# A change to a kernel

A Trainium2 kernel in raw Bass. Each change is traced through the code before it is run; then its result is given, and at the end why.

## The inputs

From the reference program:

~~~python
D_MODEL = 1024
BATCH = 1
SEQ = 256
DEPTH = 2
CHUNK = 64
N_MIXERS = 2
D_FF = 2816
PLE_DIM = 256
S5_GROUP = 16
S5_GROUPS = D_MODEL // S5_GROUP
S5_STATE = 64
SB_HEAD_DIM = 64
SB_HEADS = D_MODEL // SB_HEAD_DIM
Q_BLOCK = 128
N_A = (DEPTH + 1) // 2
N_B = DEPTH // 2
EPS = 1e-6
DT_MIN = 1e-3
DT_MAX = 1e-1
kernel_name = 'hybrid_s5_stickbreaking_macaron'
_drawn_inputs = setup_inputs
def setup_inputs(seed: int = 0) -> dict:
    key = jax.random.key(seed)
    ks = jax.random.split(key, 32)
    f32 = jnp.float32
    nrm = lambda k, shape, s: jax.random.normal(k, shape, f32) * s
    gain = lambda k, shape: 1.0 + 0.02 * jax.random.normal(k, shape, f32)
    d_in = D_MODEL ** -0.5
    a_im0 = math.pi * jnp.arange(S5_STATE, dtype=f32)
    return {
        'x': jax.random.normal(ks[0], (BATCH, SEQ, D_MODEL), f32),
        'p': jax.random.normal(ks[1], (DEPTH, BATCH, SEQ, PLE_DIM), f32),
        'ffn1_norm': gain(ks[2], (DEPTH, D_MODEL)),
        'ffn1_w1': nrm(ks[3], (DEPTH, D_MODEL, D_FF), d_in),
        'ffn1_w3': nrm(ks[4], (DEPTH, D_MODEL, D_FF), d_in),
        'ffn1_w2': nrm(ks[5], (DEPTH, D_FF, D_MODEL), D_FF ** -0.5),
        'mix_norm': gain(ks[6], (DEPTH, D_MODEL)),
        'ffn2_norm': gain(ks[7], (DEPTH, D_MODEL)),
        'ffn2_w1': nrm(ks[8], (DEPTH, D_MODEL, D_FF), d_in),
        'ffn2_w3': nrm(ks[9], (DEPTH, D_MODEL, D_FF), d_in),
        'ffn2_w2': nrm(ks[10], (DEPTH, D_FF, D_MODEL), D_FF ** -0.5),
        'ple_norm': gain(ks[11], (DEPTH, D_MODEL)),
        'ple_proj': nrm(ks[12], (DEPTH, PLE_DIM, D_MODEL), PLE_DIM ** -0.5),
        'ple_gate': nrm(ks[13], (DEPTH, D_MODEL, D_MODEL), d_in),
        's5_w_in': nrm(ks[14], (N_A, D_MODEL, D_MODEL), d_in),
        's5_a_re': -0.5 + 0.01 * jax.random.normal(ks[15], (N_A, S5_GROUPS, S5_STATE), f32),
        's5_a_im': a_im0 + 0.01 * jax.random.normal(ks[16], (N_A, S5_GROUPS, S5_STATE), f32),
        's5_log_dt': jax.random.uniform(ks[17], (N_A, S5_GROUPS), f32,
                                        math.log(DT_MIN), math.log(DT_MAX)),
        's5_b_re': nrm(ks[18], (N_A, S5_GROUPS, S5_STATE, S5_GROUP), (2 * S5_GROUP) ** -0.5),
        's5_b_im': nrm(ks[19], (N_A, S5_GROUPS, S5_STATE, S5_GROUP), (2 * S5_GROUP) ** -0.5),
        's5_c_re': nrm(ks[20], (N_A, S5_GROUPS, S5_GROUP, S5_STATE), S5_STATE ** -0.5),
        's5_c_im': nrm(ks[21], (N_A, S5_GROUPS, S5_GROUP, S5_STATE), S5_STATE ** -0.5),
        's5_d': jax.random.normal(ks[22], (N_A, D_MODEL), f32),
        's5_w_glu': nrm(ks[23], (N_A, D_MODEL, 2 * D_MODEL), d_in),
        'sb_w_qkv': nrm(ks[24], (N_B, D_MODEL, 3 * D_MODEL), d_in),
        'sb_w_o': nrm(ks[25], (N_B, D_MODEL, D_MODEL), d_in),
        'final_norm': gain(ks[26], (D_MODEL,)),
    }
def setup_inputs(seed=0):
    import zlib
    import numpy as np
    out = dict(_drawn_inputs(seed))
    spreads = {}
    factors = {'ffn1_norm': 5.244,
     'mix_norm': 12.838,
     'ffn2_norm': 6.251,
     'ple_norm': 64.0,
     's5_a_re': 64.0,
     's5_b_re': 3.119,
     's5_b_im': 3.188,
     's5_c_re': 3.149,
     's5_c_im': 3.158,
     'final_norm': 7.837}
    for name, (base, spread) in spreads.items():
        noise = np.random.default_rng([zlib.crc32(name.encode()), seed]).standard_normal(out[name].shape)
        drawn = base * np.exp(spread * noise) if base else spread * noise
        out[name] = __import__('jax').numpy.asarray(drawn.astype(out[name].dtype))
    for name, factor in factors.items():
        out[name] = (out[name] * factor).astype(out[name].dtype)
    return out
~~~

## The kernel

This version passes the check below. Parts that the changes do not touch are left out, as marked.

~~~python
from contextlib import ExitStack
import concourse.bass as bass
from concourse import mybir
F32 = mybir.dt.float32
F32R = mybir.dt.float32r
BF16 = mybir.dt.bfloat16
ALU = mybir.AluOpType
ACT = mybir.ActivationFunctionType
P = 128
EPS = 1e-6
HALF = [0, 0, 1, 0, 1, 0, 1, 0, 1, 0]
TURN = 6.28125, 0.0019354820251464844, -1.7484556e-07
ROUND = 12582912.0
class Stage:
    def __init__(self, kind, layer, index, first_chunk, operand, ffn, gates, ples):
        self.kind, self.layer = kind, layer
# ... lines 17 to 26 left out
def plan(kinds):
    stages, n, u, f, e, q = [], 0, 0, 0, 0, 0
    for index, (kind, layer) in enumerate(kinds):
# ... lines 30 to 35 left out
def hybrid_trunk(nc, x, p, ffn1_norm, ffn1_w1, ffn1_w3, ffn1_w2, mix_norm, ffn2_norm, ffn2_w1, ffn2_w3, ffn2_w2,
                 ple_norm, ple_proj, ple_gate, s5_w_in, s5_a_re, s5_a_im, s5_log_dt, s5_b_re, s5_b_im,
                 s5_c_re, s5_c_im, s5_d, s5_w_glu, sb_w_qkv, sb_w_o, final_norm, out, kinds=KINDS):
    _, T, D = x.shape
    DFF = ffn1_w1.shape[2]
    KD = D // P
    TB = T // P
    NG = DFF // 256
    NB = KD // 2
    RING = 3
    stages, n_chunks = plan(kinds)
# ... lines 47 to 49 left out
    H, S = s5_b_re.shape[3], s5_b_re.shape[2]
    NQ = D // (2 * H)
    TAU, NC = 4, T // 4
# ... lines 53 to 58 left out
    with ExitStack() as ctx:
# ... lines 60 to 70 left out
        def sem(name):
            return ctx.enter_context(nc.semaphore(name))
# ... lines 73 to 75 left out
        xT = sb("xT", [P, KD, T])
# ... lines 77 to 85 left out
        gain_rows = sb("gain_rows", [9 * KD, P])
        gain = sb("gain", [P, 9 * KD])
# ... lines 88 to 103 left out
        ident = sb("ident", [P, P])
# ... lines 105 to 110 left out
        w_state_out = sb("w_state_out", [P, 2, NQ, TAU + 1, 2, H])
# ... lines 112 to 122 left out
        tmp = sb("tmp", [P, 2, NQ * 32], at=spot["decay"])
        small = sb("small", [P, 32, NQ], at=spot["p_hi"])
# ... lines 125 to 136 left out
        pairs = [ctx.enter_context(nc.psum_tensor(f"acc{b}", [P, 2, 2, T], F32)) for b in range(NB // 2)]
        acc = [pairs[b // 2][:, b % 2] for b in range(NB)]
        bank = [ctx.enter_context(nc.psum_tensor(f"bank{b}", [P, 2, T], F32)) for b in range(2)]
        stat = ctx.enter_context(nc.psum_tensor("stat", [P, 512], F32))
        misc = ctx.enter_context(nc.psum_tensor("misc", [P, 512], F32))
# ... lines 142 to 148 stand in the diff
        p_landed = sem("p_landed")
        p_turned = sem("p_turned")
# ... lines 151 to 154 left out
        s5_turned, small_ready = sem("s5_turned"), sem("small_ready")
        c_landed, b_landed = sem("c_landed"), sem("b_landed")
        c_turned, c_ready = sem("c_turned"), sem("c_ready")
        angle_ready, lam_squared, inverse_ready = sem("angle_ready"), sem("lam_squared"), sem("inverse_ready")
        phasors_ready = sem("phasors_ready")
        pool_step = sem("pool_step")
        weights_ready = sem("weights_ready")
        dense_ready, halves_placed = sem("dense_ready"), sem("halves_placed")
        state_zeroed, state_first = sem("state_zeroed"), sem("state_first")
# ... lines 164 to 179 left out
        gain_turned = sem("gain_turned")
        gain_ready = sem("gain_ready")
        acc_done = sem("acc_done")
        x_new = sem("x_new")
# ... lines 184 to 228 left out
        def x_bank(g):
            return [acc[1].rearrange("p a t -> p (a t)"), acc[2].rearrange("p a t -> p (a t)")] if g == NB - 1 else \
                [acc[3].rearrange("p a t -> p (a t)"), misc[:, :]]
        y_bank = [stat, acc[0].rearrange("p a t -> p (a t)"), stat, misc]
        def c_half(b, i, e):
            t = acc[b].rearrange("p a t -> p (a t)").rearrange("p (q e h) -> p q e h", e=2, h=H)
            return c_in[S * e:S * e + S, i, 16 * b:16 * b + 16, :], t[S * i:S * i + S, :, e, :]
# ... lines 236 to 242 stand in the diff
        def block_rows(b, c):
            return within[b].rearrange("p (i c) x -> p i c x", c=4)[:, :, c, :]
# ... lines 245 to 249 left out
        out_bank = [bank[0], bank[1], stat.rearrange("p (k t) -> p k t", k=2), misc.rearrange("p (k t) -> p k t", k=2)]
        ple_bank = [acc[2], acc[0], acc[1], acc[2]]
        proj_bank = [bank[0], bank[1], misc.rearrange("p (k t) -> p k t", k=2), acc[3]]
        val_bank = [[t.rearrange("p a t -> p (a t)") for t in pair] for pair in ((bank[0], bank[1]), (acc[2], acc[3]))]
# ... lines 254 to 258 left out
        def _(sp):
# ... lines 260 to 273 left out
            def load_b(i):
                src = (s5_b_re, s5_b_im)[i][0].rearrange("(q e) p h -> (e p) q h", e=2)
                sp.dma_start(b_in[:, i], src).then_inc(b_landed, 16)
# ... lines 277 to 365 left out
        def _(pool):
            pool.memset(ident[:, :], 0.0).then_inc(ident_zeroed, 1)
# ... lines 368 to 374 left out
            def norm(v):
# ... lines 376 to 380 left out
                pool.tensor_tensor(square_sum[:, :, :], squares[:, 0], squares[:, 1], ALU.add).then_inc(sq, 2)
                for b in range(2, last):
                    pool.wait_ge(sq, 4 * v + b)
                    pool.wait_ge(squared, 4 * v + b + 1)
                    pool.tensor_tensor(square_sum[:, :, :], square_sum[:, :, :], squares[:, b % 2], ALU.add)\
                        .then_inc(sq, 1)
                pool.wait_ge(sq, 4 * v + last)
# ... lines 388 to 397 stand in the diff
            pool.memset(ident_b[:, :], 0.0).then_inc(masks_made, 1)
            pool.memset(masked_b[:, :], 0.0).then_inc(masks_made, 1)
# ... lines 400 to 414 left out
            def link(ins):
                links[0] += 1
                ins.then_inc(pool_step, 1)
                pool.wait_ge(pool_step, links[0])
            def tt(o, a, b, op=ALU.mult):
                link(pool.tensor_tensor(o, a, b, op))
            def ts(o, a, m, b):
# ... lines 422 to 442 stand in the diff
                    link(pool.tensor_tensor(skip[r], ident[r, r].unsqueeze(1).broadcast_to([32, KD, 32]),
                                            small[r, 3, 0:KD].unsqueeze(2).broadcast_to([32, KD, 32]), ALU.mult))
# ... lines 445 to 454 stand in the diff
                    tt(o_re, x, y, ALU.subtract)
                    tt(x, a_re, b_im)
                    tt(y, a_im, b_re)
                    tt(o_im, x, y, ALU.add)
# ... lines 459 to 467 stand in the diff
                tt(sm(t0), sm(decay_log), sm(lam_re))
                tt(sm(t1), a_im[1], sm(lam_im))
                tt(sm(fr), sm(t0), sm(t1), ALU.add)
# ... lines 471 to 483 stand in the diff
                def dense_table(i, p_re, p_im, values, signs):
                    p_re, p_im = over(p_re, H), over(p_im, H)
                    for part, op in enumerate(signs):
                        tt(xy[0], p_re, values[:, part])
                        tt(xy[1], p_im, values[:, 1 - part])
                        if part == 0 and i >= 2:
                            pool.wait_ge(halves_placed, 2 * i - 2)
# ... lines 491 to 496 stand in the diff
                for j in range(1, TAU + 1):
# ... lines 498 to 503 stand in the diff
                for _ in range(2):
                    tt(sm(mag), sm(mag), sm(mag))
                e_re, e_im = sm(E), sm(E + 1)
                product(e_re, e_im, sm(cos), sm(sin), sm(cos), sm(sin), sm(t0), sm(t1))
                product(sm(fr), sm(fi), e_re, e_im, e_re, e_im, sm(t0), sm(t1))
                link(pool.memset(turn_cos[:, :, 0:1], 1.0))
                link(pool.memset(turn_sin[:, :, 0:1], 0.0))
                n, cur, new = 1, (sm(fr), sm(fi)), (e_re, e_im)
                def doubled():
                    xn = [tmp[:, i, 0:NQ * n].rearrange("p (q c) -> p q c", c=n) for i in range(2)]
                    product(turn_cos[:, :, n:2 * n], turn_sin[:, :, n:2 * n], turn_cos[:, :, 0:n], turn_sin[:, :, 0:n],
                            over(cur[0], n), over(cur[1], n), *xn)
                while n < NC:
                    doubled()
                    if 2 * n < NC:
                        product(*new, *cur, *cur, sm(t0), sm(t1))
                    cur, new, n = new, cur, 2 * n
# ... lines 521 to 527 stand in the diff
                    s5_parameters()
                if st.kind == "attn":
                    attention()
        @block.scalar
# ... lines 532 to 538 stand in the diff
                act.wait_ge(raw_landed[slot], uses * 16)
                if not isinstance(n, int) or n >= RING:
                    act.wait_ge(pe_done, n - (RING - 1))
                act.activation(w_hi[:, slot, 0:width], raw[:, slot, 0:width], ACT.Copy).then_inc(hi_done, 1)
# ... lines 543 to 545 left out
            def high_parts(v, u, b):
                act.wait_ge(x_new, 4 * v + b + 1)
                for k in (2 * b, 2 * b + 1):
                    act.activation(op_hi[:, HALF[u], k, :], xT[:, k, :], ACT.Copy,
                                   scale=gain_col(stages[v], k)).then_inc(op_hi_done, 1)
            def square(v, b):
                act.wait_ge(x_new, 4 * v + b + 1)
                if b >= 2 or v > 0:
                    act.wait_ge(squares_used, 4 * v + 2 * (b >= 2))
                act.activation(squares[:, b % 2], xT[:, 2 * b:2 * b + 2, :], ACT.Square).then_inc(squared, 1)
# ... lines 556 to 560 left out
            def ffn(st, nxt):
# ... lines 562 to 567 left out
                def do_g_hi(g, half):
                    act.wait_ge(prod_done, base + g + 1)
                    act.activation(g_hi[:, half], prod[:, :, :], ACT.Copy).then_inc(g_hi_done, 1)
                split(n0 + 3)
# ... lines 572 to 577 stand in the diff
                def part(n, j, g):
                    m = n0 + j - 2
                    if nxt.kind == "s5" and isinstance(n, int):
                        take_turned(n + j - 3 - n0)
                    split_hi(n + j, m % RING, g * 2 + (m // RING + 1))
                    if nxt.kind == "s5" and isinstance(n, int):
# ... lines 584 to 591 stand in the diff
                            zero_state(1)
                        if (g, j) == (4, 2):
                            first_state()
# ... lines 595 to 620 left out
            def ffn_in_two(st, nxt):
                n0, base = st.n0, NG * st.f
                def copy_low(h, n):
                    act.wait_ge(pe_done, n)
                    act.activation(low_part[:, h], pairs[h][:, :, 1, :], ACT.Copy).then_inc(low_copied, 1)
                for g in range(NG):
# ... lines 627 to 642 left out
                    act.activation(g_all[:, 2 * g:2 * g + 2, 0, :], prod[:, :, :], ACT.Copy).then_inc(g_hi_done, 1)
# ... lines 644 to 672 left out
            def s5_in():
                act.wait_ge(s5_landed, 16 * 4)
                act.activation(s5_rows[:, 2, :].rearrange("q (e p) -> q e p", e=2),
                               dt_rows[:, :].unsqueeze(2).broadcast_to([NQ, 2, S]), ACT.Copy).then_inc(rows_spread, 1)
            def s5_take():
                act.wait_ge(s5_turned, 1)
                act.activation(small[:, 2, :], misc[:, P + NQ * 2:P + NQ * 3], ACT.Exp).then_inc(small_ready, 1)
                act.activation(small[:, 0:2, :].rearrange("p i q -> p (i q)"), misc[:, P:P + 2 * NQ], ACT.Copy)\
                    .then_inc(small_ready, 1)
                act.activation(small[:, 3, 0:KD], misc[:, P + NQ * 3:P + NQ * 3 + KD], ACT.Copy).then_inc(small_ready, 1)
            def c_take(b):
# ... lines 684 to 688 left out
                ins.then_inc(c_ready, 1)
            def zero_state(i):
                half = w_state_out[:, 1, 16 * i:16 * i + 16].rearrange("p q t e h -> p (q t e h)")
                act.activation(half.rearrange("p (n c) -> p n c", c=P), zeros_b[:, :].unsqueeze(1).broadcast_to([P, 20, P]),
                               ACT.Copy).then_inc(state_zeroed, 1)
            def first_state():
                act.wait_ge(state_zeroed, 4)
                act.wait_ge(c_ready, 2)
                for e in range(2):
                    r = slice(64 * e, 64 * e + 64)
                    for part in range(2):
                        act.activation(w_state_out[r, part, :, 0, e, :], c_in[r, part], ACT.Copy).then_inc(state_first, 1)
            def place_halves(i):
                act.wait_ge(dense_ready, 2 * i + 2)
                for e in range(2):
                    r = slice(64 * e, 64 * e + 64)
                    o = w_in_state[r, :, :, i, e, :] if i < TAU else w_state_out[r, :, :, i - TAU + 1, e, :]
                    act.activation(o, dense[r, i % 2].rearrange("p i (q h) -> p i q h", h=H), ACT.Copy).then_inc(halves_placed, 1)
            def s5_phasors():
                act.wait_ge(angle_ready, 1)
                act.activation(small[:, 6, :], small[:, 4, :], ACT.Exp).then_inc(phasors_ready, 1)
                act.activation(small[:, 8, :], small[:, 5, :], ACT.Sin).then_inc(phasors_ready, 1)
                act.activation(small[:, 7, :], small[:, 5, :], ACT.Abs).then_inc(rows_spread, 1)
                act.wait_ge(rows_spread, 2)
                act.activation(small[:, 7, :], small[:, 7, :], ACT.Sin, scale=-1.0, bias=half_pi[:, 0:1])\
                    .then_inc(phasors_ready, 1)
            def s5_blocks(c):
# ... lines 716 to 721 left out
                for quad in (2, 3):
                    r = slice(32 * quad, 32 * quad + 32)
                    act.activation(o[r, :, 32 * quad:P], o[0:32, :, 0:P - 32 * quad], ACT.Copy).then_inc(block_taken, 1)
            def take_turned(c):
# ... lines 726 to 730 left out
                act.activation(w_in_state[:, s % 2, 4 * i:4 * i + 4].rearrange("p q t e h -> p (q t e h)"), stat[:, :],
                               ACT.Copy).then_inc(turned_taken, 1)
            def s5(st, nxt):
                n0, zu = st.n0, st.u + 1
                def place(j):
                    act.wait_ge(u_turned, j + 1)
                    act.activation(u_steps[:, 8 * j:8 * j + 8, :].rearrange("p q c -> p (q c)"),
                                   bank[j % 2].rearrange("p a t -> p (a t)"), ACT.Copy).then_inc(u_placed, 1)
# ... lines 739 to 766 left out
            def attention(st, nxt):
# ... lines 768 to 781 left out
                def rounded_drop(h):
# ... lines 783 to 785 left out
                    act.activation(drop_both[:, h % DEPTH, 0], drop[:, h % DEPTH], ACT.Copy).then_inc(drop_hi_done, 1)
# ... lines 787 to 800 left out
                for s in range(STEPS):
# ... lines 802 to 808 left out
                    else:
# ... lines 810 to 815 left out
                        if s >= 3:
                            j = (s - 3) // 2
                            act.wait_ge(o_done, 2 * j + 2)
                            act.activation(op_hi[:, HALF[o_set], j, :], o_bank, ACT.Copy).then_inc(op_hi_done, 1)
                for j in range(NB):
                    split(n0 + 31 + j)
                    prep(nxt.v, nxt.u, [j])
# ... lines 823 to 834 stand in the diff
            if any(o.kind == "s5" for o in stages):
                s5_in()
# ... lines 837 to 839 left out
            for st, nxt in zip(stages, stages[1:] + [None]):
                if st.kind[:3] == "ffn":
                    (ffn_in_two if st.v else ffn)(st, nxt)
                if st.kind == "s5":
                    s5(st, nxt)
# ... lines 845 to 856 left out
        def _(dve):
            def split_lo(n, slot, width=1024):
                dve.wait_ge(hi_done, n + 1)
                dve.tensor_tensor(w_lo[:, slot, 0:width], raw[:, slot, 0:width], w_hi[:, slot, 0:width].bitcast(F32),
                                  ALU.subtract).then_inc(lo_done, 1)
# ... lines 862 to 873 left out
            def stat_mean(v):
                dve.wait_ge(sum_col, v + 1)
                dve.tensor_scalar(mean_sq[:, :], stat[:, 0:TB], 1.0 / D, EPS, ALU.mult, ALU.add).then_inc(mean_ready, 1)
# ... lines 877 to 884 left out
            def residual_from_acc(v, u, f, n):
                dve.wait_ge(x_new, 4 * v)
                for b in range(NB):
                    dve.wait_ge(acc_done, NB * f + b + 1)
                    dve.scalar_tensor_tensor(out=xT[:, 2 * b:2 * b + 2, :], in0=acc[b][:, :, :], scalar=0.5,
                                             in1=xT[:, 2 * b:2 * b + 2, :], op0=ALU.mult, op1=ALU.add)\
                                                 .then_inc(x_new, 1)
# ... lines 892 to 897 left out
            def link(ins, wait=True):
                links[0] += 1
# ... lines 900 to 908 stand in the diff
                def take_a(n, g):
                    dve.wait_ge(pe_done, n + 1)
                    if st.f or not isinstance(g, int) or g:
                        dve.wait_ge(silu_done, base + g)
                    dve.tensor_tensor(a_n[:, :, :], bank[0][:, :, :], r_bc, ALU.mult).then_inc(a_taken, 1)
                def take_b(n, g):
                    dve.wait_ge(pe_done, n + 1)
                    dve.tensor_tensor(b_n[:, :, :], bank[1][:, :, :], r_bc, ALU.mult).then_inc(b_taken, 1)
# ... lines 917 to 920 left out
                    dve.tensor_tensor(prod[:, :, :], silu[:, :, :], b_n[:, :, :], ALU.mult).then_inc(prod_done, 1)
                def do_g_lo(g, half):
                    dve.wait_ge(g_hi_done, base + g + 1)
# ... lines 924 to 939 stand in the diff
                        s5_blocks(n + j - 3 - n0)
                def group(g):
# ... lines 942 to 964 left out
            def ffn_in_two(st, nxt):
# ... lines 966 to 968 left out
                def sum_a(g):
# ... lines 970 to 972 left out
                    dve.tensor_tensor(a_n[:, :, :], pairs[0][:, :, 0, :], low_part[:, 0], ALU.add).then_inc(a_taken, 1)
                def norm_a(g):
                    dve.wait_ge(a_taken, base + g + 1)
                    dve.tensor_tensor(a_n[:, :, :], a_n[:, :, :], r_bc, ALU.mult).then_inc(a_normed, 1)
                def take_b(g):
                    dve.wait_ge(pe_done, n0 + 4 * g + 4)
                    dve.wait_ge(low_copied, copied + 2 * g + 2)
                    dve.tensor_tensor(b_n[:, :, :], pairs[1][:, :, 0, :], low_part[:, 1], ALU.add).then_inc(b_taken, 1)
# ... lines 981 to 983 left out
                    dve.tensor_tensor(prod[:, :, :], silu[:, :, :], b_n[:, :, :], ALU.mult).then_inc(prod_done, 1)
                def low_g(g):
                    dve.wait_ge(g_hi_done, base + g + 1)
                    dve.tensor_tensor(g_all[:, 2 * g:2 * g + 2, 1, :], prod[:, :, :], g_all[:, 2 * g:2 * g + 2, 0, :].bitcast(F32),
                                      ALU.subtract).then_inc(g_lo_done, 1)
                def residual(j):
# ... lines 990 to 992 left out
                    dve.tensor_tensor(b_n[:, :, :], y[:, :, 0, :], low_part[:, j % 2], ALU.add).then_inc(down_summed, 1)
# ... lines 994 to 997 left out
                    dve.wait_ge(x_new, 4 * nxt.v)
                    dve.tensor_tensor(xj, xj, b_n[:, :, :], ALU.add).then_inc(x_new, 1)
# ... lines 1000 to 1030 left out
            def p_low(q):
                dve.wait_ge(p_hi_done, q + 1)
                dve.tensor_tensor(p_lo[:, :, :], misc[:, :].rearrange("p (k t) -> p k t", k=2), p_hi[:, :, :].bitcast(F32),
                                  ALU.subtract).then_inc(p_lo_done, 1)
            def ple(st, nxt):
# ... lines 1036 to 1044 left out
                for j in range(NB):
# ... lines 1046 to 1048 left out
                    dve.tensor_tensor(a_n[:, :, :], ple_bank[j][:, :, :], r_bc, ALU.mult).then_inc(gate_taken, 1)
# ... lines 1050 to 1052 left out
                    dve.tensor_tensor(b_n[:, :, :], proj_bank[j][:, :, :], silu[:, :, :], ALU.mult).then_inc(gated, 1)
# ... lines 1054 to 1083 left out
            def s5(st, nxt):
# ... lines 1085 to 1091 left out
                A, B, C, E = (t.rearrange("p a t -> p (a t)") for t in (a_n, b_n, silu, prod))
# ... lines 1093 to 1105 left out
                def turn_back(g):
# ... lines 1107 to 1113 left out
                    link(dve.tensor_tensor(A, x_re, cos, ALU.mult), wait=False)
                    link(dve.tensor_tensor(B, x_im, sin, ALU.mult), wait=False)
                    link(dve.tensor_tensor(C, x_im, cos, ALU.mult), wait=False)
                    link(dve.tensor_tensor(E, x_re, sin, ALU.mult))
                    link(dve.tensor_tensor(A, A, B, ALU.add), wait=False)
                    dve.tensor_tensor(C, C, E, ALU.subtract).then_inc(x_back, 1)
                def scan(g):
                    cos, sin, fall = tables(g)
                    dve.wait_ge(dve_step, links[0])
                    dve.tensor_tensor_scan(B, fall, A, 0.0, ALU.mult, ALU.add).then_inc(scanned, 1)
                    dve.wait_ge(x_back, g + 1)
                    dve.tensor_tensor_scan(E, fall, C, 0.0, ALU.mult, ALU.add).then_inc(scanned, 1)
                    dve.wait_ge(scanned, 2 * g + 2)
                    link(dve.tensor_tensor(A, B, cos, ALU.mult), wait=False)
# ... lines 1128 to 1130 left out
                    dve.tensor_tensor(s_re, A, C, ALU.subtract).then_inc(state_re, 1)
                    dve.wait_ge(state_re, g + 1)
                    link(dve.tensor_tensor(A, B, sin, ALU.mult), wait=False)
                    link(dve.tensor_tensor(C, E, cos, ALU.mult))
                    dve.tensor_tensor(s_im, A, C, ALU.add).then_inc(state_im, 1)
                for i in range(24):
# ... lines 1137 to 1141 left out
                    if i >= 8:
                        which, j, half = GLU[i - 8]
                        if half and which == OUT:
# ... lines 1145 to 1149 left out
                            dve.tensor_tensor(b_n[:, :, :], y[:, :, :], silu[:, :, :], ALU.mult).then_inc(gated, 1)
                            dve.wait_ge(gated, st.e + j + 1)
                            dve.wait_ge(x_new, 4 * v)
                            xj = xT[:, 2 * j:2 * j + 2, :]
                            dve.tensor_tensor(xj, xj, b_n[:, :, :], ALU.add).then_inc(x_new, 1)
                split(n0 + 26)
                op_low(v, u, NB - 1)
            def attention(st, nxt):
# ... lines 1158 to 1167 left out
                def take_out(j):
                    xj = xT[:, 2 * j:2 * j + 2, :]
                    dve.wait_ge(x_new, 4 * nxt.v)
                    dve.tensor_tensor(xj, xj, out_bank[j][:, :, :], ALU.add).then_inc(x_new, 1)
# ... lines 1172 to 1185 left out
                def low_drop(h):
                    dve.wait_ge(drop_hi_done, h + 1)
                    dve.tensor_tensor(drop_both[:, h % DEPTH, 1], drop[:, h % DEPTH],
                                      drop_both[:, h % DEPTH, 0].bitcast(F32), ALU.subtract).then_inc(drop_lo_done, 1)
                def drop_of(h):
# ... lines 1191 to 1193 left out
                    dve.scalar_tensor_tensor(out=drop[:, h % DEPTH], in0=z_bank[h % Z_BANKS][:, 0:HW], scalar=0.0,
                                             in1=z_log[:, h % DEPTH], op0=ALU.max, op1=ALU.add).then_inc(drop_done, 1)
                for s in range(STEPS):
# ... lines 1197 to 1204 left out
                    else:
# ... lines 1206 to 1209 left out
                        if s >= 3:
                            j = (s - 3) // 2
                            dve.wait_ge(op_hi_done, KD * o_set + j + 1)
                            dve.tensor_tensor(op_lo[:, HALF[o_set], j, :], o_bank, op_hi[:, HALF[o_set], j, :].bitcast(F32),
                                              ALU.subtract).then_inc(op_lo_done, 1)
                for j in range(NB):
                    dve.wait_ge(pe_done, n0 + 29 + j)
# ... lines 1217 to 1228 stand in the diff
            op_low(0, 0, 3)
            split(2)
            for st, nxt in zip(stages, stages[1:] + [None]):
                if st.kind[:3] == "ffn":
                    (ffn_in_two if st.v else ffn)(st, nxt)
                if st.kind == "s5":
                    s5(st, nxt)
# ... lines 1236 to 1239 left out
                if st.kind == "final":
                    stat_mean(st.v)
                    dve.wait_ge(r_ready, st.v + 1)
                    for tb in range(TB):
                        for j in range(NB // 2):
                            dve.wait_ge(out_turned, j + 1)
                            dve.tensor_scalar(rows_in[:, tb, 256 * j:256 * j + 256], acc[j][:, tb, :], r_col[:, tb:tb + 1],
                                              None, ALU.mult).then_inc(out_rows[0], 1)
        @block.tensor
        def _(pe):
# ... lines 1250 to 1294 left out
            def ple(st):
                n0, u = st.n0, st.u
                pe.wait_ge(p_lo_done, st.q + 1)
                for early in (True, False):
                    for kt in range(2):
                        if early:
                            pe.wait_ge(lo_done, n0 + kt + 1)
                        else:
                            pe.wait_ge(x_new, 4 * st.v + 4)
# ... lines 1304 to 1314 left out
            def s5_turn():
# ... lines 1316 to 1319 left out
                pe.transpose(misc[:, P + NQ * 3:P + NQ * 3 + KD], s5_rows[0:KD, 3, :], ident[0:KD, 0:KD]).then_inc(s5_turned, 1)
# ... lines 1321 to 1353 left out
            def s5(st):
# ... lines 1355 to 1441 left out
            def exponent(h):
                zb = z_bank[h % Z_BANKS]
                pe.wait_ge(drop_lo_done, h + 1)
                def add(o, a, b):
# ... lines 1446 to 1541 left out
            def wide(h, m, wh, wl, x, first, last):
# ... lines 1543 to 1545 left out
            def ffn_in_two(st, nxt):
# ... lines 1547 to 1561 left out
                pe.wait_ge(x_new, 4 * v + 2)
                for g in range(NG):
# ... lines 1564 to 1568 left out
                    if g == 0:
                        pe.wait_ge(x_new, 4 * v + 4)
# ... lines 1571 to 1581 left out
                for j in range(NB):
# ... lines 1583 to 1587 left out
                    for c in range(6):
# ... lines 1589 to 1591 left out
                        for kk in kks:
# ... lines 1593 to 1595 left out
                            for m in range(2):
                                cols = slice((kk * 2 + m) * P, (kk * 2 + m + 1) * P)
                                mm = wide(h, m, w_hi[:, n % RING, cols], w_lo[:, n % RING, cols], g_all[:, f], f == 0,
                                          f == 2 * NG - 1)
# ... lines 1600 to 1606 stand in the diff
                                          p_rows[:, tb, kt * P:(kt + 1) * P], ident[:, :])
                mm.then_inc(p_turned, 1)
            def ffn(st, nxt):
# ... lines 1610 to 1627 left out
                if st.v:
                    pe.wait_ge(x_new, 4 * v)
# ... lines 1630 to 1632 left out
                    pe.wait_ge(gate_ready, st.e - 3)
                up(n0, n0, 0, ready=False, hooks={7: s5_turn} if nxt.kind == "s5" else {})
# ... lines 1635 to 1641 stand in the diff
                                              p_rows[:, tb, kt * P:(kt + 1) * P], ident[:, :])
                    mm.then_inc(p_turned, 1)
# ... lines 1644 to 1650 left out
                def whole(g, first=False):
# ... lines 1652 to 1656 left out
                    if first:
                        pe.wait_ge(c_ready, 2)
# ... lines 1659 to 1672 left out
                    if m % 2:
                        mm.then_inc(acc_done, 1)
# ... lines 1675 to 1689 stand in the diff
                    (ffn_in_two if st.v else ffn)(st, nxt)
                if st.kind == "s5":
                    s5(st)
# ... lines 1693 to 1729 left out
~~~

## The check

Each version is built for the chip and then run in the instruction-level simulator with its race detector on. The run must end, and the outputs must be finite and agree with the reference within bounds. A version can fail by a data race, a semaphore race, a deadlock, NaN or inf, wrong values, a read of memory that it has not written, or a refusal by the build. The simulator fills memory that was never written with NaN and refuses most reads of bytes that still belong to an earlier tile. The race detector takes semaphore waits and drains, with what follows from them, as order. Queue order serves between TensorE's matmuls and transposes, except in the row-tile case below; on another engine it does not order a compute instruction's write after an earlier compute instruction's read, whatever the distance. It also counts as data races, when nothing orders them, two engines on one PSUM bank and 32-partition quadrant, reads included; two matmuls from different row tiles of one tiling mode into one bank and quadrant; and two Pool instructions in which different Q7 cores both read or both write the same 16 partitions, the cores being counted from each operand's start partition. A wait on an engine's compute instruction covers its earlier compute instructions. Most reads of SBUF or PSUM bytes last written under another tensor's name are refused, padding included.

## Change 1, to the kernel above

~~~diff
--- before.py
+++ after.py
@@ -142,7 +142,7 @@
         raw_landed = [sem(f"raw_landed{s}") for s in range(RING)]
         hi_done, lo_done, pe_done = sem("hi_done"), sem("lo_done"), sem("pe_done")
         rows_landed = sem("rows_landed")
-        gains_landed = sem("gains_landed")
+        first_gain_landed, gains_landed = sem("first_gain_landed"), sem("gains_landed")
         consts_ready = sem("consts_ready")
         ident_zeroed = sem("ident_zeroed")
         x_turned = sem("x_turned")
@@ -236,7 +236,7 @@
         z_set = [o.u + 1 for o in stages if o.kind == "s5"]
         def peeled(nxt):
             return 3 if nxt.kind == "s5" else 1
-        HALVES_AT = [(3, 3), (3, 6), (4, 4), (5, 2), (5, 5), (6, 4), (7, 2), (7, 6)]
+        HALVES_AT = [(2, 5), (3, 2), (3, 6), (4, 4), (5, 2), (5, 6), (6, 4), (7, 2)]
         def block_at(c):
             i = c - (CHUNKS["ffn1"] - 4 - NQ // 2 + 1)
             return i if 0 <= i < NQ // 2 else None
@@ -388,10 +388,6 @@
                 pool.tensor_tensor(square_sum[:, 0], square_sum[:, 0], square_sum[:, 1], ALU.add).then_inc(sum_ready, 1)
                 pool.wait_ge(mean_ready, v + 1)
                 pool.tensor_tensor(r_col[:, :], mean_sq[:, :], minus_half[:, :], ALU.pow).then_inc(r_ready, 1)
-                if v == 0 and any(o.kind == "s5" for o in stages):
-                    s5_angles()
-                    s5_skip()
-                    pool.memset(w_state_out[:, 0, NQ // 2:], 0.0).then_inc(state_zeroed, 1)
             pool.wait_ge(consts_ready, 5)
             pool.memset(minus_tri[:, :].bitcast(F32), -1.0).then_inc(masks_made, 1)
             pool.memset(minus_ones[:, :].bitcast(F32), -1.0).then_inc(masks_made, 1)
@@ -422,21 +418,6 @@
                 link(pool.tensor_scalar(o, a, m, b, ALU.mult, ALU.add))
             def sm(i):
                 return small[:, i, :]
-            def s5_angles():
-                lam_re, lam_im, dt, decay_log, angle, t0, t1, t2 = (sm(i) for i in (0, 1, 2, 4, 5, 11, 12, 13))
-                pool.wait_ge(small_ready, 3)
-                link(pool.tensor_scalar(lam_re, lam_re, -1e-4, None, ALU.min))
-                tt(t1, lam_re, lam_re)
-                tt(t2, lam_im, lam_im)
-                pool.tensor_tensor(t2, t1, t2, ALU.add).then_inc(lam_squared, 1)
-                tt(angle, lam_im, dt)
-                tt(decay_log, lam_re, dt)
-                ts(t0, angle, 1.0 / (2 * 3.141592653589793), ROUND)
-                link(pool.tensor_scalar(t0, t0, -ROUND, None, ALU.add))
-                for part in TURN:
-                    link(pool.tensor_scalar(t1, t0, -part, None, ALU.mult))
-                    tt(angle, angle, t1, ALU.add)
-                pool.tensor_scalar(angle, angle, 3.1415925, -3.1415925, ALU.min, ALU.max).then_inc(angle_ready, 1)
             def s5_skip():
                 for quad in range(4):
                     r = slice(32 * quad, 32 * quad + 32)
@@ -445,10 +426,7 @@
             def s5_parameters():
                 lam_re, lam_im, dt, skip_col, decay_log, angle, mag, cos, sin, fr, fi, t0, t1, t2 = range(14)
                 A, F, E = 14, 22, 0
-                pool.wait_ge(inverse_ready, 1)
                 pool.wait_ge(phasors_ready, 3)
-                pool.wait_ge(b_landed, 16 * 2)
-                pool.wait_ge(c_ready, 2)
                 def product(o_re, o_im, a_re, a_im, b_re, b_im, x, y):
                     tt(x, a_re, b_re)
                     tt(y, a_im, b_im)
@@ -459,9 +437,20 @@
                 a_re = [None] + [sm(A + j) for j in range(4)]
                 a_im = [None] + [sm(A + 4 + j) for j in range(4)]
                 f_re, f_im = [sm(F + j) for j in range(4)], [sm(F + 4 + j) for j in range(4)]
-                wide = [tmp[:, i, 0:3 * NQ].rearrange("p (j q) -> p j q", j=3) for i in range(2)]
-                def alike(x, n):
-                    return x.unsqueeze(1).broadcast_to([P, n, NQ])
+                a_all = small[:, A:A + 8, :].rearrange("p (i j) q -> p i j q", i=2)
+                f_all = small[:, F:F + 8, :].rearrange("p (i j) q -> p i j q", i=2)
+                def complex_product(o, a, b_re, b_im, xy):
+                    x, y = xy
+                    tt(x, a, b_re)
+                    tt(y, a, b_im)
+                    tt(o[:, 0], x[:, 0], y[:, 1], ALU.subtract)
+                    tt(o[:, 1], x[:, 1], y[:, 0], ALU.add)
+                def scratch_of(n):
+                    xy = [tmp[:, i, 0:2 * n * NQ].rearrange("p (i j q) -> p i j q", i=2, j=n) for i in range(2)]
+                    return xy if n > 1 else [t[:, :, 0, :] for t in xy]
+                def alike(x, n=1):
+                    return x.unsqueeze(1).broadcast_to([P, 2, NQ]) if n == 1 else \
+                        x.unsqueeze(1).unsqueeze(1).broadcast_to([P, 2, n, NQ])
                 tt(a_re[1], sm(mag), sm(cos))
                 tt(a_im[1], sm(mag), sm(sin))
                 link(pool.tensor_scalar(sm(decay_log), a_re[1], -1.0, None, ALU.add))
@@ -471,13 +460,12 @@
                 tt(sm(t0), a_im[1], sm(lam_re))
                 tt(sm(t1), sm(decay_log), sm(lam_im))
                 tt(sm(fi), sm(t0), sm(t1), ALU.subtract)
+                pool.wait_ge(inverse_ready, 1)
                 tt(f_re[0], sm(fr), sm(t2))
                 tt(f_im[0], sm(fi), sm(t2))
-                product(a_re[2], a_im[2], a_re[1], a_im[1], a_re[1], a_im[1], sm(t0), sm(t1))
-                product(small[:, A + 2:A + 4, :], small[:, A + 6:A + 8, :], small[:, A:A + 2, :], small[:, A + 4:A + 6, :],
-                        alike(a_re[2], 2), alike(a_im[2], 2), *(x[:, 0:2] for x in wide))
-                product(small[:, F + 1:F + 4, :], small[:, F + 5:F + 8, :], small[:, A:A + 3, :], small[:, A + 4:A + 7, :],
-                        alike(f_re[0], 3), alike(f_im[0], 3), *wide)
+                complex_product(a_all[:, :, 1, :], a_all[:, :, 0, :], alike(a_re[1]), alike(a_im[1]), scratch_of(1))
+                complex_product(a_all[:, :, 2:4, :], a_all[:, :, 0:2, :], alike(a_re[2], 2), alike(a_im[2], 2), scratch_of(2))
+                complex_product(f_all[:, :, 1:4, :], a_all[:, :, 0:3, :], alike(f_re[0], 3), alike(f_im[0], 3), scratch_of(3))
                 def over(x, n):
                     return x.unsqueeze(2).broadcast_to([P, NQ, n])
                 xy = [tmp[:, i, 0:NQ * H].rearrange("p (q h) -> p q h", h=H) for i in range(2)]
@@ -491,6 +479,8 @@
                         o = dense[:, i % 2, part].rearrange("p (q h) -> p q h", h=H)
                         pool.tensor_tensor(o, xy[0], xy[1], op).then_inc(dense_ready, 1)
                         pool.wait_ge(dense_ready, 2 * i + part + 1)
+                pool.wait_ge(b_landed, 16 * 2)
+                pool.wait_ge(c_ready, 2)
                 for tau in range(TAU):
                     dense_table(tau, f_re[TAU - 1 - tau], f_im[TAU - 1 - tau], b_in, (ALU.subtract, ALU.add))
                 pool.wait_ge(state_zeroed, 4)
@@ -498,6 +488,7 @@
                     if j == TAU:
                         pool.memset(within[0][:, :, :], 0.0).then_inc(weights_ready, 1)
                     dense_table(TAU + j - 1, a_re[j], a_im[j], c_in, (ALU.add, ALU.subtract))
+                s5_skip()
                 pool.wait_ge(state_first, 4)
                 pool.memset(within[1][:, :, :], 0.0).then_inc(weights_ready, 1)
                 pool.wait_ge(halves_placed, 2 * 2 * TAU)
@@ -521,7 +512,8 @@
                 ts(decay[:, :, :], over(sm(mag), NC), 1.0, 0.0)
                 pool.memset(decay[:, :, 0:1], 0.0).then_inc(turns_ready, 1)
             link(pool.memset(w_in_state[:, :, :, :, :, :], 0.0))
-            pool.memset(w_state_out[:, 0, 0:NQ // 2], 0.0).then_inc(state_zeroed, 1)
+            for i in range(2):
+                pool.memset(w_state_out[:, 0, 16 * i:16 * i + 16], 0.0).then_inc(state_zeroed, 1)
             for st in stages:
                 norm(st.v)
                 if st.v == 0 and any(o.kind == "s5" for o in stages):
@@ -532,7 +524,7 @@
         def _(act):
             for i, src in enumerate(norms):
                 act.dma_start(gain_rows[2 * i * KD:2 * (i + 1) * KD, :], src.rearrange("l (k p) -> (l k) p", p=P))\
-                    .then_inc(gains_landed, 16)
+                    .then_inc(gains_landed if i else first_gain_landed, 16)
             act.dma_start(gain_rows[8 * KD:9 * KD, :], final_norm.rearrange("(k p) -> k p", p=P))\
                 .then_inc(gains_landed, 16)
             def split_hi(n, slot, uses, width=1024):
@@ -572,6 +564,7 @@
                 s5_take()
                 split(n0 + 4)
                 c_take(0)
+                s5_phasors()
                 split(n0 + 5)
                 c_take(1)
                 do_silu(0)
@@ -584,8 +577,6 @@
                         s5_blocks(n + j - 3 - n0)
                         if (g, j) in HALVES_AT:
                             place_halves(HALVES_AT.index((g, j)))
-                        if (g, j) == (1, 4):
-                            s5_phasors()
                         if (g, j) == (2, 3):
                             zero_state(0)
                         if (g, j) == (2, 6):
@@ -823,12 +814,17 @@
             act.preload_act_table_set("exp_and_others")
             split(0)
             act.wait_ge(gain_turned, 1)
-            act.activation(gain[:, :], misc[:, 0:9 * KD], ACT.Copy).then_inc(gain_ready, 1)
+            act.activation(gain[:, 0:KD], misc[:, 0:KD], ACT.Copy).then_inc(gain_ready, 1)
             act.wait_ge(gain_ready, 1)
             high_parts(0, 0, 0)
             high_parts(0, 0, 1)
             split(1)
+            act.wait_ge(x_turned, 4)
+            act.wait_ge(x_new, 3)
+            act.activation(xT[:, 6:8, :], acc[3][:, :, :], ACT.Copy).then_inc(x_new, 1)
             high_parts(0, 0, 2)
+            act.wait_ge(gain_turned, 2)
+            act.activation(gain[:, KD:9 * KD], misc[:, KD:9 * KD], ACT.Copy).then_inc(gain_ready, 1)
             high_parts(0, 0, 3)
             square(0, 0)
             square(0, 1)
@@ -900,9 +896,25 @@
                 ins.then_inc(dve_step, 1)
                 if wait:
                     dve.wait_ge(dve_step, links[0])
+            lam_re, lam_im, dt, decay_log, angle, t0, t1, t2 = (small[:, i, :] for i in (0, 1, 2, 4, 5, 11, 12, 13))
+            def s5_angles():
+                dve.wait_ge(small_ready, 3)
+                link(dve.tensor_tensor(angle, lam_im, dt, ALU.mult), wait=False)
+                link(dve.tensor_scalar(lam_re, lam_re, -1e-4, None, ALU.min))
+                link(dve.tensor_scalar(t0, angle, 1.0 / (2 * 3.141592653589793), ROUND, ALU.mult, ALU.add), wait=False)
+                link(dve.tensor_tensor(decay_log, lam_re, dt, ALU.mult))
+                link(dve.tensor_scalar(t0, t0, -ROUND, None, ALU.add))
+                for part in TURN:
+                    link(dve.scalar_tensor_tensor(out=angle, in0=t0, scalar=-part, in1=angle, op0=ALU.mult, op1=ALU.add))
+                dve.tensor_scalar(angle, angle, 3.1415925, -3.1415925, ALU.min, ALU.max).then_inc(angle_ready, 1)
+            def s5_squares():
+                dve.tensor_tensor(t1, lam_re, lam_re, ALU.mult).then_inc(lam_squared, 1)
+                dve.tensor_tensor(t2, lam_im, lam_im, ALU.mult).then_inc(lam_squared, 1)
             def s5_inverse():
-                dve.wait_ge(lam_squared, 1)
-                dve.reciprocal(small[:, 13, :], small[:, 13, :]).then_inc(inverse_ready, 1)
+                dve.wait_ge(lam_squared, 2)
+                dve.tensor_tensor(t2, t1, t2, ALU.add).then_inc(lam_squared, 1)
+                dve.wait_ge(lam_squared, 3)
+                dve.reciprocal(t2, t2).then_inc(inverse_ready, 1)
             r_bc = r_row[:, :].unsqueeze(1).broadcast_to([P, 2, T])
             def ffn(st, nxt):
                 n0, base, v = st.n0, NG * st.f, st.v
@@ -924,16 +936,17 @@
                     dve.tensor_tensor(g_lo[:, half], prod[:, :, :], g_hi[:, half].bitcast(F32), ALU.subtract)\
                         .then_inc(g_lo_done, 1)
                 split(n0 + 3)
+                s5_angles()
                 split(n0 + 4)
                 stat_mean(v)
+                s5_squares()
                 stat_diag(v)
+                s5_inverse()
                 stat_row(v)
                 dve.wait_ge(r_row_ready, v + 1)
                 take_a(n0 + 1, 0)
                 split(n0 + 5)
                 take_b(n0 + 3, 0)
-                if nxt.kind == "s5":
-                    s5_inverse()
                 def part(n, j):
                     split_lo(n + j, (n0 + j - 2) % RING)
                     if nxt.kind == "s5" and isinstance(n, int):
@@ -1217,12 +1230,15 @@
                     take_out(j)
                     split(n0 + 31 + j)
                     op_low(nxt.v, nxt.u, j)
-            for b in range(NB):
+            def x_take(b):
                 dve.wait_ge(x_turned, b + 1)
                 dve.tensor_copy(xT[:, 2 * b:2 * b + 2, :], acc[b][:, :, :]).then_inc(x_new, 1)
+            x_take(0)
+            x_take(1)
             split(0)
             dve.wait_ge(gain_ready, 1)
             op_low(0, 0, 0)
+            x_take(2)
             op_low(0, 0, 1)
             split(1)
             op_low(0, 0, 2)
@@ -1600,7 +1616,7 @@
                         mm.then_inc(pe_done, 1)
             def turn_p(q):
                 pe.wait_ge(p_landed, 16 * (q + 1))
-                pe.wait_ge(gain_ready, 1)
+                pe.wait_ge(gain_ready, 2)
                 for kt in range(2):
                     for tb in range(TB):
                         mm = pe.transpose(misc[:, kt * T + tb * P:kt * T + (tb + 1) * P],
@@ -1635,7 +1651,7 @@
                 pe.wait_ge(x_new, 4 * v + 4)
                 if nxt.kind == "ple":
                     pe.wait_ge(p_landed, 16 * (nxt.q + 1))
-                    pe.wait_ge(gain_ready, 1)
+                    pe.wait_ge(gain_ready, 2)
                     for kt in range(2):
                         for tb in range(TB):
                             mm = pe.transpose(misc[:, kt * T + tb * P:kt * T + (tb + 1) * P],
@@ -1675,15 +1691,20 @@
                 pe.matmul(bank[0][:, 0, 0:2], zeros_b[:, :], zeros_b[:, 0:2], start=True, stop=True).then_inc(pe_done, 2)
             pe.wait_ge(consts_ready, 5)
             pe.wait_ge(rows_landed, 16 * TB)
+            def turn_gains(R):
+                pe.transpose(misc[:, 0:R], gain_rows[0:R, :], ident[0:R, 0:R]).then_inc(gain_turned, 1)
             for k in range(KD):
+                if k == 4:
+                    pe.wait_ge(first_gain_landed, 16)
+                    turn_gains(2 * KD)
                 for tb in range(TB):
                     mm = pe.transpose(acc[k // 2][:, k % 2, tb * P:(tb + 1) * P], rows_in[:, tb, k * P:(k + 1) * P],
                                       ident[:, :])
                 if k % 2:
                     mm.then_inc(x_turned, 1)
-            pe.wait_ge(gains_landed, 16 * 5)
-            R = 9 * KD
-            pe.transpose(misc[:, 0:R], gain_rows[0:R, :], ident[0:R, 0:R]).then_inc(gain_turned, 1)
+            pe.wait_ge(gains_landed, 16 * 4)
+            pe.wait_ge(gain_ready, 1)
+            turn_gains(9 * KD)
             pe.wait_ge(masks_made, 7)
             for st, nxt in zip(stages, stages[1:] + [None]):
                 if st.kind[:3] == "ffn":
~~~

### Trace

**Step 1. The hunks in order.**
- `first_gain_landed` is new; the first gain DMA increments it, and the other four keep `gains_landed`.
- `HALVES_AT` is shifted.
- Pool `norm` loses `s5_angles`, `s5_skip` and the memset of the second half of `w_state_out[:, 0]`; that memset moves to start-up as the second of two of 16 rows.
- Pool `s5_angles` is removed; DVE gets `s5_angles`, `s5_squares` and a longer `s5_inverse` on `small` slots 0, 1, 2, 4, 5, 11, 12, 13.
- `s5_parameters`: `inverse_ready`, `b_landed` and `c_ready` waits move down; products become `complex_product` on `tmp`; `s5_skip` is called late.
- ACT: `s5_phasors` moves up after `c_take(0)`; the gain copy splits in two; ACT copies `acc[3]` to `xT[6:8]`.
- DVE: `x_take` covers 0 to 2, interleaved with `op_low`.
- PE: two gain transposes to `misc`; `gain_ready` thresholds of 2.

**Step 2. Gains.** Does the first transpose read only landed rows? DMA i=0 writes `gain_rows[0:16]`; `turn_gains(2 * KD)` reads rows 0:16 after `first_gain_landed` 16. Three other norms plus the final norm give 16*4 on `gains_landed`, all of them. The second transpose writes `misc[:, 0:72]` over the columns ACT read; `pe.wait_ge(gain_ready, 1)` puts that after ACT's read, so the bank is not shared in time. ACT's second read waits `gain_turned` 2. `turn_p` and the ple prefetch wait `gain_ready` 2. The waits of `s5_turn` are left out; `high_parts(0, 0, 3)` follows the second gain copy on ACT, so a PE instruction that has waited for its `op_hi_done` is after that copy.

**Step 3. x.** Can `x_new` be met by the wrong increments? DVE makes 1, 2, 3 in order; ACT waits `x_new` 3 before making 4. ACT runs `high_parts` 0 and 1 first, and needs the third take. DVE reaches `x_take(2)` after `op_low(0, 0, 0)`, which needs only `high_parts(0, 0, 0)` and `gain_ready` 1. There is no cycle. `acc[3]` is a full 2 KiB bank, read after `x_turned` 4. `high_parts(0, 0, 3)` waits for 4 through its own `act.wait_ge(x_new, 4 * v + b + 1)`.

**Step 4. state_zeroed and HALVES_AT.** NQ is 32, so rows 0:16 and 16:32 are both zeroed, giving 2 from Pool; `zero_state(0)` and `zero_state(1)` give 2 from ACT. The waits of 4 need all of them. `place_halves(0)` at (2, 5) needs `dense_ready` 2, and Pool needs `phasors_ready`, `inverse_ready`, `c_ready` 2 and `b_landed` for that. The first three are issued before the group loop on their engines. Table 4 waits `state_zeroed` 4, with `zero_state(1)` at (2, 6); place 4, the first into `w_state_out`, is at (5, 2), after `first_state` at (4, 2). No cycle appears in the printed order.

**Step 5. Product arithmetic.** With A=14, `a_all[:, i, j]` is slot 14+4i+j, so j=0 is the first power. `x = a*b_re`, `y = a*b_im`, then `x[0]-y[1]` and `x[1]+y[0]` are the real and imaginary parts. Second power goes to j=1, third and fourth to 2:4 from 0:2 times `a[2]`, and `f_all` 1:4 from `a_all` 0:3 times `f[0]`. The largest scratch is 2*3*32 = 192 elements of 1024. `s5_skip` reads slot 3, which nothing in `s5_parameters` writes. Values are right.

**Step 6. DVE angles.** `angle` and `lam_re` are written, then a link wait on 2 covers both before `t0` and `decay_log`; a wait on 4 follows before the rounding is subtracted; each turn part waits. `angle_ready` comes last, and ACT waits for it. ACT's `s5_take` precedes the phasors and needs only PE's `s5_turned`, so `small_ready` 3 can be met while DVE waits.

**Step 7. Slots t0, t1, t2 between DVE and Pool.** Who may touch slot 12 while Pool starts? DVE, after `angle_ready`, runs `split(n0 + 4)`, `stat_mean(v)`, then `dve.tensor_tensor(t1, lam_re, lam_re, ALU.mult)`, then `stat_diag`, then `dve.tensor_tensor(t2, t1, t2, ALU.add)` which reads slot 12, and the reciprocal that raises `inverse_ready`.

Pool, after `norm(0)`, enters `s5_parameters` with only `pool.wait_ge(phasors_ready, 3)`. It then makes `mag*cos`, `mag*sin`, the subtraction of 1, `t0`, and `tt(sm(t1), a_im[1], sm(lam_im))`. Here `t1` is again slot 12 by `range(14)`. It writes slot 12 a second time before `fi`. Only after that comes `pool.wait_ge(inverse_ready, 1)`.

In the earlier version `inverse_ready` stood first and the sum of squares was Pool's own, so slot 12 was private to Pool.

**Step 8. Does another edge order them?** `phasors_ready` follows `angle_ready`, which is before `s5_squares` in DVE's queue, so it covers nothing from the squares on. `mean_ready` comes from `stat_mean`, also before `s5_squares`. `r_ready` is Pool's own, and `stat_diag` appears to consume it; that puts DVE's read of slot 12 later than `r_ready`, on the same side as Pool's writes. Between the two streams remains ACT's path: `split(n0 + 4)` and `c_take(0)`, which depends on PE's `c_turned`. The PE lines that issue those transposes are left out. To save the pair, that PE work would have to follow something DVE raises at or after the sum in `s5_inverse`, such as `inverse_ready`, the `r_row_ready` of `stat_row` or `a_taken`. A wait on `stat_diag` alone would cover the write by `s5_squares` but not the read in `s5_inverse`. No printed line gives such an edge.

The Trainium skill's architecture page says the engines run in parallel and synchronise only through semaphores, so Pool's writes to slot 12 and DVE's write and read of it are unordered. If Pool's write fell between DVE's write and its read, `t2` would be wrong; the detector objects to the pair in any case.

**Step 9. Neighbours.** Slot 13 is read by Pool only after `inverse_ready`, so that moved wait protects t2, not t1. Slot 11 is last used by DVE in `s5_angles`, which `phasors_ready` covers. `decay_log` is overwritten by Pool after ACT's Exp, covered by the same wait. `b_in` and `c_in` are first read in `dense_table`, after their moved waits.

**Step 10. Weighing.** The gain, x, state and product edits close on printed lines. Slot 12 of `small` does not: the wait that guarded all the scratch now guards only t2, while the new DVE squares use t1. The forecast is a data race between Pool's `sm(t1)` write and DVE's `t1` accesses, with the only doubt in the unseen place of the c transposes.

Verdict before the run: it fails with a data race (chance of passing: 10 in 100).

### Result

The version failed with a data race.

~~~text
RaceCondition: Single-core race (core 0)
WRITE(small_98) without proper synchronization with prior op READ(small_98) which is DVE instruction #31, but this WRITE is only synchronized with DVE instructions through #26.
Prior Instruction I-3357 : DVE TensorTensor wait:S[lam_squared]>=2 out=[dt.float32@small_98_set+416:[[1024, 128], [1, 32]]] in=[dt.float32@small_98_set+384:[[1024, 128], [1, 32]], dt.float32@small_98_set+416:[[1024, 128], [1, 32]]] op=AluOpType.add  update:S[lam_squared]++1
Current Instruction I-822 :  PL TensorTensor wait:S[pool_step]>=5 out=[dt.float32@small_98_set+384:[[1024, 128], [1, 32]]] in=[dt.float32@small_98_set+576:[[1024, 128], [1, 32]], dt.float32@small_98_set+32:[[1024, 128], [1, 32]]] op=AluOpType.mult  update:S[pool_step]++1
~~~

## Trying a fix

Step 7 found this. I-822 writes `small` at +384, slot 12, as `tt(sm(t1), a_im[1], sm(lam_im))`; the unordered read is I-3357, the sum in `s5_inverse`. `pool.wait_ge(inverse_ready, 1)` must precede that write; there it also covers the write in `s5_squares`.

~~~diff
--- before.py
+++ after.py
@@ -456,4 +456,5 @@
                 link(pool.tensor_scalar(sm(decay_log), a_re[1], -1.0, None, ALU.add))
                 tt(sm(t0), sm(decay_log), sm(lam_re))
+                pool.wait_ge(inverse_ready, 1)
                 tt(sm(t1), a_im[1], sm(lam_im))
                 tt(sm(fr), sm(t0), sm(t1), ALU.add)
@@ -461,5 +462,4 @@
                 tt(sm(t1), sm(decay_log), sm(lam_im))
                 tt(sm(fi), sm(t0), sm(t1), ALU.subtract)
-                pool.wait_ge(inverse_ready, 1)
                 tt(f_re[0], sm(fr), sm(t2))
                 tt(f_im[0], sm(fi), sm(t2))
~~~

The reciprocal that raises `inverse_ready` follows both DVE uses of slot 12, so the earlier wait orders every Pool write of it. Pool has already raised `r_ready` by then, and no printed DVE line before `s5_inverse` needs `s5_parameters`, so no cycle is expected. The remaining risk is the late `s5_skip`: it follows the first `weights_ready` increment, and the waits of the lines that read `skip` are left out. Chance of passing: 80 in 100.

The patched version failed with a data race.

~~~text
RaceCondition: Single-core race (core 0)
READ(skip_72) without proper synchronization with prior op WRITE(skip_72) which is Pool instruction #99, but this READ is only synchronized with Pool instructions through #98.
Prior Instruction I-967 :  PL TensorTensor wait:S[dense_ready]>=16 out=[dt.float32@skip_72_set:[[256, 32], [1, 256]]] in=[dt.float32@ident_79_set:[[128, 32], [0, 8], [1, 32]], dt.float32@small_98_set+96:[[1024, 32], [1, 8], [0, 32]]] op=AluOpType.mult  update:S[pool_step]++1
Current Instruction I-3427 : DVE TensorTensor wait:S[block_done]>=1 out=[dt.float32@misc_set:[[512, 128], [128, 4], [1, 32]]] in=[dt.float32@misc_set:[[512, 128], [128, 4], [1, 32]], dt.float32@skip_72_set:[[256, 128], [1, 128]]] op=AluOpType.add  update:S[block_skip]++1
~~~

### A second try, on top of the first

The first fault is gone; one that it hid now shows. I-967, Pool instruction #99, is the first `tensor_tensor` of `s5_skip`, writing `skip[0:32]` after Pool has waited for `dense_ready` 16. I-3427 on DVE adds `skip` to `misc` after `block_done` 1 and is ordered only through Pool's #98. There are 2 * TAU = 8 tables with two increments each, so 16 is the last table: #98 is likely its final write, reaching DVE through `place_halves`, PE and `block_done`. The change called `s5_skip()` after that table, where no increment seen by DVE follows it; `norm(0)` had called it before every table. The four writes must precede the last table's increments. Placed under `if j == TAU:`, they also precede the `weights_ready` increment of `within[0]`, and stay out of `norm`.

~~~diff
--- before.py
+++ after.py
@@ -487,7 +487,7 @@
                 for j in range(1, TAU + 1):
                     if j == TAU:
+                        s5_skip()
                         pool.memset(within[0][:, :, :], 0.0).then_inc(weights_ready, 1)
                     dense_table(TAU + j - 1, a_re[j], a_im[j], c_in, (ALU.add, ALU.subtract))
-                s5_skip()
                 pool.wait_ge(state_first, 4)
                 pool.memset(within[1][:, :, :], 0.0).then_inc(weights_ready, 1)
~~~

All four writes of `skip` now stand before the last table in Pool's queue, so the order that already reached #98 covers them. Each is linked through `pool_step`, so neighbouring Pool instructions on other cores stay apart, and slot 3 of `small` was filled before the phasors that Pool waited for. No wait on another engine is added, so no new cycle arises. The remaining risk is another hidden race, on a left-out line. Chance of passing: 84 in 100.

The patched version passed the check.

The run confirms both orders in the simulator; the patched version was not run on a chip. The patch cures both faults, giving up the overlap of Pool's `t1` to `fi` products with `s5_inverse`. "must precede that write" is too strong: a separate slot for one engine's `t1` would also do. "must precede the last table's increments" is too strong as well: a semaphore raised after the last write of `skip`, and awaited by DVE before its add, would also do. "no increment seen by DVE follows it" is shown by the message only for the reported read: `within[1]` raises `weights_ready` later, and the lines that wait for it are left out. The path through `place_halves` and PE rests on left-out lines.

## Why change 1 failed

The rule is that two accesses by different engines to the same bytes, at least one of them a write, need an order between them from semaphore waits or drains, or from what follows from these. It is the check's, and the Trainium skill's architecture page supports it: engines are ordered only by semaphores.

The second fault falls under the same rule from the producer's side: a wait on an engine's compute instruction covers its earlier compute instructions, not those after it.

On a chip the first hazard is real, since a Pool write between DVE's write and its read of slot 12 would corrupt the sum; whether timing ever lets it happen is not run.

The trace in hindsight. Steps 7 and 8 decided the first fault and reached the reported pair. Step 8 rested on left-out PE lines for `c_turned`; the first message closes that doubt. Step 2 also leaned on unseen waits of `s5_turn`; the patched version keeps those gain hunks and passed the simulator. Step 5 checked what `s5_skip` reads but not when `skip` is read, and that was the second fault, which the first one hid. Step 10 said that the gain edits close on printed lines, though Step 2 had leaned on left-out ones, and it weighed slot 12 but not the late `s5_skip`.

To carry over. When a calculation moves to another engine, or a wait moves down past scratch writes, list each scratch slot both engines name and find the waits or drains that order every pair of accesses of which at least one is a write. When a producer moves later, check that the increment its readers rely on is still raised by its last write or after it.
